# A change to a kernel

A Trainium2 kernel in Tile for eight cores. Each change is traced through the code before it is run; then its result is given, and at the end why.

## The inputs

From the reference program:

~~~python
D_MODEL = 1024
BATCH = 1
SEQ = 512
DEPTH = 1
RET_HEADS = 4
RET_DK = 64
RET_DV = 128
RET_CHUNK = 128
NSA_HEADS = 8
NSA_GROUPS = 2
NSA_HPG = NSA_HEADS // NSA_GROUPS
NSA_DH = 64
CMP_LEN = 32
CMP_STRIDE = 16
CMP_HIDDEN = 128
SLC_LEN = 64
SLC_TOPK = 16
WIN = 512
NSA_QB = 64
D_FF = ((8 * D_MODEL + 3 * 256 - 1) // (3 * 256)) * 256
ROPE_THETA = 10000.0
EPS = 1e-6
NEG = -1e30
FORCE = 1e6
IN_SIZES = (RET_HEADS * RET_DK, RET_HEADS * RET_DK, RET_HEADS * RET_DV, RET_HEADS * RET_DV,
            NSA_HEADS * NSA_DH,
            NSA_GROUPS * NSA_DH, NSA_GROUPS * NSA_DH,
            NSA_GROUPS * NSA_DH, NSA_GROUPS * NSA_DH,
            NSA_GROUPS * NSA_DH, NSA_GROUPS * NSA_DH,
            3 * NSA_HEADS)
IN_COLS = sum(IN_SIZES)
IN_SPLITS = tuple(int(v) for v in np.cumsum(IN_SIZES)[:-1])
MIX_WIDTH = RET_HEADS * RET_DV + NSA_HEADS * NSA_DH
kernel_name = 'hybrid_retention_nsa_block'
_drawn_inputs = setup_float32
def setup_float32(seed: int = 0) -> dict:
    key = jax.random.key(0)
    k = jax.random.split(key, 20)
    def nrm(kk, shape, s):
        return jax.random.normal(kk, shape, jnp.float32) * s
    L, D, DH = DEPTH, D_MODEL, NSA_DH
    return {
        'x': nrm(k[0], (BATCH, SEQ, D), 1.0),
        'c': nrm(k[1], (BATCH, D), 1.0),
        'ln_mix_g': 1.0 + nrm(k[2], (L, D), 0.02),
        'ln_ffn_g': 1.0 + nrm(k[3], (L, D), 0.02),
        'w_ada': nrm(k[4], (L, D, 6 * D), 0.5 * D ** -0.5),
        'b_ada': nrm(k[5], (L, 6 * D), 0.01),
        'w_in': nrm(k[6], (L, D, IN_COLS), D ** -0.5),
        'cmp_pe_k': nrm(k[7], (L, CMP_LEN, DH), 0.02),
        'cmp_w1_k': nrm(k[8], (L, CMP_LEN * DH, CMP_HIDDEN), (CMP_LEN * DH) ** -0.5),
        'cmp_w2_k': nrm(k[9], (L, CMP_HIDDEN, DH), CMP_HIDDEN ** -0.5),
        'cmp_pe_v': nrm(k[10], (L, CMP_LEN, DH), 0.02),
        'cmp_w1_v': nrm(k[11], (L, CMP_LEN * DH, CMP_HIDDEN), (CMP_LEN * DH) ** -0.5),
        'cmp_w2_v': nrm(k[12], (L, CMP_HIDDEN, DH), CMP_HIDDEN ** -0.5),
        'w_out': nrm(k[13], (L, MIX_WIDTH, D), MIX_WIDTH ** -0.5),
        'w_ff_gate': nrm(k[14], (L, D, D_FF), D ** -0.5),
        'w_ff_up': nrm(k[15], (L, D, D_FF), D ** -0.5),
        'w_ff_down': nrm(k[16], (L, D_FF, D), D_FF ** -0.5),
        'ln_final_g': 1.0 + nrm(k[17], (D,), 0.02),
    }
def setup_float32(seed=0):
    import zlib
    import numpy as np
    out = dict(_drawn_inputs(seed))
    spreads = {}
    factors = {'ln_mix_g': 8.0,
     'ln_ffn_g': 8.0,
     'b_ada': 5.059,
     'cmp_pe_k': 8.0,
     'cmp_w1_k': 4.308,
     'cmp_w2_k': 4.128,
     'cmp_pe_v': 51.091,
     'ln_final_g': 8.009}
    for name, (base, spread) in spreads.items():
        noise = np.random.default_rng([zlib.crc32(name.encode()), seed]).standard_normal(out[name].shape)
        drawn = base * np.exp(spread * noise) if base else spread * noise
        out[name] = jnp.asarray(drawn.astype(out[name].dtype))
    for name, factor in factors.items():
        out[name] = (out[name] * factor).astype(out[name].dtype)
    return out
def setup_inputs():
    return {k: jnp.asarray(v).astype(jnp.bfloat16) for k, v in setup_float32(0).items()}
~~~

## The kernel

This version passes the check below. Parts that the changes do not touch are left out, as marked.

~~~python
import contextlib
import numpy as np
import ml_dtypes
from concourse import bass, mybir
from concourse.kernels.custom_comms.operand import DstId, remote_transfer
from concourse.libnrt import PhysicalAddress, get_dma_mask_from_physical, logical_to_physical_core_id
F32 = mybir.dt.float32
BF = mybir.dt.bfloat16
F16 = mybir.dt.float16
ACT = mybir.ActivationFunctionType
ALU = mybir.AluOpType
AX = mybir.AxisListType
G = [list(range(8))]
EPS = 1e-6
S, D, NT = 512, 1024, 4
NEG = -1e30
def input_shard_spec():
    allax = ("core_a", "core_b", "hbm")
    return {
        "x": (None, allax, None),
        "c": (None, allax),
        "w_ada": (None, allax, None),
        "w_ff_gate": (None, None, allax),
        "w_ff_up": (None, None, allax),
        "w_ff_down": (None, allax, None),
    }
def _quad_writes(lg, parity):
    first = lg - lg % 4
    src = logical_to_physical_core_id(lg, parity, trn_type="TRN2")
    taken, writes = 0, []
    for member in range(first, first + 4):
        dst = logical_to_physical_core_id(member, parity, trn_type="TRN2")
        free = get_dma_mask_from_physical(src, dst) & ~taken
        mask = sum(1 << e for e in [e for e in range(16) if free >> e & 1][:4])
        taken |= mask
        writes.append((PhysicalAddress.from_phys(dst), mask))
    return writes
def _root_write(lg, parity):
    src, dst = [logical_to_physical_core_id(c, parity, trn_type="TRN2") for c in (lg, lg - lg % 8)]
    return PhysicalAddress.from_phys(dst), get_dma_mask_from_physical(src, dst)
def _tables():
# ... lines 42 to 46 left out
    P = np.zeros((128, 128))
    for o in range(128):
        if o % 64 < 32:
            P[o + 32, o] = -1.0
        else:
            P[o - 32, o] = 1.0
    eye = np.eye(128)
    idup = np.zeros((128, 128))
    pdup = np.zeros((128, 128))
    for hlf in range(2):
        for top in range(2):
            idup[64 * top:64 * top + 64, 64 * hlf:64 * hlf + 64] = eye[0:64, 0:64]
            pdup[64 * top:64 * top + 64, 64 * hlf:64 * hlf + 64] = P[0:64, 0:64]
    f16 = np.concatenate([eye, P, idup, pdup, np.cos(cang), np.sin(cang),
                          np.cos(ang), np.sin(ang)], 1).astype(np.float16)
    i = np.arange(128)
    mqk = np.where(i[None, :] <= i[:, None], 0.0, NEG)
    t = (np.arange(NT)[None, :] * 128 + i[:, None])
    ce = np.arange(32) * 16 + 31
    cm = np.where((ce[None, None, :] <= t[:, :, None]) & (np.arange(32) < 31), 0.0, NEG).reshape(128, 128)
    tT = np.arange(NT)[:, None, None] * 128 + i[None, None, :]
    cmT = np.where((ce[None, :, None] <= tT) & (np.arange(32) < 31)[None, :, None], 0.0, NEG).reshape(128, 128)
    blk = (i[:, None] // 32 == np.arange(4)[None, :]).astype(np.float64)
    valid = (t >= 31).astype(np.float64)
    two = (i[:, None] % 64 == i[None, :] % 64).astype(np.float64)
    b16 = np.concatenate([eye, two, mqk, mqk.T, cm, cmT, valid, blk], 1).astype(bf)
    lg = np.log(1.0 - 2.0 ** (-5.0 - np.arange(4)))
    dec = np.zeros((8, 128, 256), np.float16)
# ... lines 75 to 79 left out
def kernel(tc, ins, outs):
# ... lines 81 to 91 left out
    mm = nc.tensor.matmul
    act, vec, pool, sync = nc.scalar, nc.vector, nc.gpsimd, nc.sync
    ts, tt, stt = vec.tensor_scalar, vec.tensor_tensor, vec.scalar_tensor_tensor
    with tc.tile_pool(name="sb", bufs=1) as sb, tc.tile_pool(name="wk", bufs=2) as wk, \
            tc.psum_pool(name="pso", bufs=1) as pso, tc.psum_pool(name="ps", bufs=7) as psp, contextlib.ExitStack() as stack, tc.manual_schedule():
        def ps(shape, dt=F32):
            return psp.tile(shape, dt, name="b", tag="b")
        def sbt(shape, dt, name):
            return sb.tile(shape, dt, name=name)
        dsts = {}
        for n, shape, dt in (("ev0", [128, 8, 16], F32), ("eHt0", [128, 8, 320], F16), ("eHt1", [128, 8, 192], F16), ("eD", [128, 4, S], F16),
# ... lines 103 to 106 left out
            dsts[n] = sbt(shape, dt, n)
        vec.memset(dsts["eO0"][:], 0.0)
        pool.memset(dsts["eO1"][:], 0.0)
        cc = stack.enter_context(tc.collective(replica_groups=G, shared_outs=[t[:] for t in dsts.values()], sems=len(dsts) + 6))
        sem = dict(zip([*dsts, "eO2", "eO3", "eO4", "eO5", "eO6", "eO7"], cc.sems))
        arrivals = []
        def settle(eng, names):
            idle = eng.nop()
            for n in names:
                tc.add_manual_dep(idle.ins, n, mybir.DependencyInfo(mybir.DependencyClass.Sync, mybir.DependencyReason.DATA))
        def gather(n, src, pat="R p f -> S p R f", kind="repeat"):
            inc = cc.remote_dma_broadcast_einops(dsts[n][:], src, remote_sem=sem[n], **{kind: pat})
            arrivals.append(cc.wait_inc(sem[n], inc, acquire=[dsts[n][:]]).ins.name)
        def quad_gather(n, src):
            dst = dsts[n]
            for arm in tc.SwitchCoreId([mybir.EngineType.Pool]):
                lg = arm.logical % 128
                cc.remote_dma_fused([
                    remote_transfer(dst_ids=[DstId(rid=pa.rid, pnc=pa.pnc)], dma_engine_mask=mask,
                                    remote_sem=sem[n].sem, src=src, dst=dst[:, lg % 4])
                    for pa, mask in _quad_writes(lg, arm.node_id_4 & 1)])
            arrivals.append(cc.wait_inc(sem[n], 16, acquire=[dst[:]]).ins.name)
        def send_root(pieces):
            total = sum(bin(_root_write(lg, 0)[1]).count("1") for lg in range(8))
            for arm in tc.SwitchCoreId([mybir.EngineType.Pool]):
                lg = arm.logical % 128
                pa, mask = _root_write(lg, arm.node_id_4 & 1)
                for n, dst, src in pieces:
                    cc.remote_dma_fused([remote_transfer(dst_ids=[DstId(rid=pa.rid, pnc=pa.pnc)], dma_engine_mask=mask,
                                                         remote_sem=sem[n].sem, src=src, dst=dst[:, lg % 8])])
                if lg % 8 == 0:
                    for n, dst, _ in pieces:
                        cc.wait_inc(sem[n], total, acquire=[dst])
        def bc(ap, n=64):
            return ap.unsqueeze(2).broadcast_to([128, ap.shape[1], n])
# ... lines 142 to 144 left out
        cfs = sbt([128, 576], F16, "cfs")
        cos = sbt([128, 1024], F16, "cos")
        vr = sbt([64, 128], BF, "vr")
        cbs = sbt([128, 776], BF, "cbs")
        wadav = ins["w_ada"][0]
        act.dma_start(out=xo[:], in_=ins["x"][0])
        sync.dma_start(out=wada[:, 0:2048], in_=wadav[:, 0:2048])
        pid = sync.partition_id()
        vpid = vec.partition_id()
        nmz = sbt([128, NT, 2, 64], BF, "nmz")
        act.dma_start(out=cv[:], in_=ins["c"][0].rearrange("(p o) -> p o", o=1))
        act.dma_start(out=cbs[:, 0:256], in_=cb[:, 0:256])
# ... lines 157 to 160 left out
        act.preload_act_table_set("natural_log_exp_and_others")
        gr, i4, i3, rh = pid // 4, pid % 4, (pid % 4) % 3, pid // 2
        vi4, vg4 = vpid % 4, (vpid // 4) * 4
        win = ins["w_in"][0].rearrange("(k p) c -> p k c", p=128)
        def lw(dst, off, n):
            sync.dma_start(out=dst, in_=win[:, :, bass.ds(off, n)])
        wD = sbt([128, 8, 128], BF, "wD")
        wA = sbt([128, 8, 128], BF, "wA")
# ... lines 169 to 171 left out
        same = sbt([128, 128], BF, "same")
        role = sbt([128, 2], F32, "role")
        lw(wD[:, :, 0:64], gr * 64 + i3 * 128 + ((i3 + 1) // 2) * 128 + 2048, 64)
        lw(wD[:, :, 64:128], gr * 64 + i3 * 128 + ((i3 + 1) // 2) * 256 + 2176, 64)
        sync.dma_start(out=cos[:], in_=cf[:, 576:1600])
        sync.dma_start(out=role[:], in_=crole[bass.ds(i3, 1)].rearrange("o p c -> (o p) c"))
        lw(wA[:, :, 0:64], pid * 64 + 1536, 64)
        lw(wA[:, :, 64:128], rh * 64 + 256, 64)
        al, lo, hi = slice(0, 128), slice(0, 64), slice(64, 128)
        idf, Pf, idd, Pd = cfs[:, 0:128], cfs[:, 128:256], cfs[:, 256:384], cfs[:, 384:512]
        ccos, csin = cfs[:, 512:544], cfs[:, 544:576]
        idb, two, mqk, mkq = cbs[:, 0:128], cbs[:, 128:256], cbs[:, 256:384], cbs[:, 384:512]
        cmq, cmk, valid, blk = cbs[:, 512:640], cbs[:, 640:768], cbs[:, 768:772], cbs[:, 772:776]
        ones = sbt([128, 128], BF, "ones")
        vec.memset(ones[:], 1.0)
        epsc = sbt([128, 1], F32, "epsc")
        vec.memset(epsc[:], EPS)
        vaug = sbt([128, NT, 2, 65], F16, "vaug")
        pool.memset(vaug[:], 1.0)
        kraw = sbt([64, 32], F16, "kraw")
        vc = sbt([128, NT, 65], BF, "vc")
        hidv = sbt([128, 4, 32], F16, "hidv")
        pool.memset(kraw[:], 0.0)
        pool.memset(hidv[:], 0.0)
        pool.memset(nmz[:], 0.0)
        def rstd(out, ms, n, part=128):
            act.activation(out, ms, ACT.Ln, scale=1.0 / n, bias=epsc[0:part])
            act.activation(out, out, ACT.Exp, scale=-0.5)
        pw = pso.tile([128, 8, 64], F32, name="pw", tag="o")
        wsrc = sbt([128, 512], BF, "wsrc")
        pool.memset(wsrc[:], 0.0)
        def warm(n, dst):
            for _ in range(n):
                mm(dst.rearrange("p k t -> p (k t)") if len(dst.shape) == 3 else dst, lhsT=wsrc[:, 0:128], rhs=wsrc[:], start=True, stop=True)
        cc_ = sbt([128, 1], F32, "cc_")
        ce = sbt([128, 1], F32, "ce")
# ... lines 208 to 214 left out
        tt(out=rs[:], in0=ss2[:, 0:1], in1=ss2[:, 1:2], op=ALU.add)
        act.activation(ce[:], cc_[:], ACT.Exp, scale=-1.0)
        rstd(rs[:], rs[:], D, 64)
        ts(out=ce[:], in0=ce[:], scalar1=1.0, scalar2=None, op0=ALU.add)
        vec.reciprocal(out=ce[:], in_=ce[:])
        tt(out=csl[:], in0=ce[:], in1=cc_[:], op=ALU.mult)
        md = sbt([128, 48], F32, "md")
        vT = sbt([128, 64], F32, "vT")
        bT8 = sbt([128, 48], F32, "bT8")
        def mod_part(lo_, hi_):
            n = hi_ - lo_
            mp = ps([128, n])
            for c in range(lo_, hi_):
                mm(mp[:, c - lo_:c - lo_ + 1], lhsT=wada[:, c * 128:c * 128 + 128], rhs=csl[:], start=True, stop=True)
            return mp
        def mod_send(mp, lo_, hi_):
            mo = sbt([128, hi_ - lo_], F32, f"mo{lo_}")
            tt(out=mo[:], in0=mp[:], in1=bT8[:, lo_:hi_], op=ALU.add)
            gather(f"ev{lo_}", mo[:])
            return mo
        def mod_done(lo_, hi_):
            vec.tensor_reduce(out=md[:, lo_:hi_], in_=dsts[f"ev{lo_}"][:].rearrange("p r c -> p c r"), axis=AX.X, op=ALU.add)
        pv = ps([128, 64], BF)
        nc.tensor.transpose(pv[:], vr[:], idb[0:64, 0:64])
        act.activation(vT[:], pv[:], ACT.Copy)
        xn = sbt([64, D], F16, "xn")
        ts(out=xn[:], in0=xo[:], scalar1=rs[:], scalar2=None, op0=ALU.mult)
        wB = sbt([128, 8, 64], BF, "wB")
        pool.tensor_copy(out=wada[0:1, 2048:2049], in_=xn[0:1, 0:1])
        sync.dma_start(out=wada[:, 2048:4096], in_=wadav[:, 2048:4096])
        lw(wB[:, :, :], rh * 64, 64)
        mp1 = mod_part(0, 16)
        ts(out=bT8[:], in0=vT[:, 0:48], scalar1=0.125, scalar2=None, op0=ALU.mult)
        mo0 = mod_send(mp1, 0, 16)
        pt = ps([128, 8, 64], F16)
        for k in range(8):
            nc.tensor.transpose(pt[:, k], xn[:, k * 128:k * 128 + 128], idf[0:64, 0:64])
        xnT = sbt([128, 8, 64], F16, "xnT")
        act.copy(xnT[:], pt[:])
        px = ps([128, 8, 64], BF)
        for k in range(8):
            nc.tensor.transpose(px[:, k], xo[:, k * 128:k * 128 + 128], idb[0:64, 0:64])
        xT = sbt([128, 8, 64], F32, "xT")
        act.copy(xT[:], px[:])
        warm(11, pw[:])
        mod_done(0, 16)
        a1 = sbt([128, 8], F32, "a1")
        stt(out=a1[:], in0=md[:, 8:16], scalar=1.0, in1=vT[:, 48:56], op0=ALU.add, op1=ALU.mult)
        hO = [sbt([128, 5, 64], F16, "hO0"), sbt([128, 3, 64], F16, "hO1")]
        for k in range(5):
            ts(out=hO[0][:, k], in0=xnT[:, k], scalar1=a1[:, k:k + 1], scalar2=md[:, k:k + 1], op0=ALU.mult, op1=ALU.add)
        for k in range(5, 8):
            act.activation(hO[1][:, k - 5], xnT[:, k], ACT.Identity, bias=md[:, k:k + 1], scale=a1[:, k:k + 1])
        eHt = [dsts["eHt0"], dsts["eHt1"]]
        for i in range(2):
            gather(f"eHt{i}", hO[i][:].rearrange("p k t -> p (k t)"))
        wV = sbt([128, 8, 131], BF, "wV")
        wG = sbt([128, 8, 24], BF, "wG")
        wR = sbt([128, 8, 128], BF, "wR")
        dec = sbt([128, 256], F16, "dec")
        w2 = sbt([128, 2, 64], BF, "w2")
        wo = sbt([128, 8, D], BF, "wo")
        vec.tensor_copy(out=wV[0:1, 0, 0:1], in_=hO[1][0:1, 2, 0:1])
        lw(wV[:, :, 0:128], rh * 128 + 512, 128)
        sync.dma_start(out=wG[:], in_=win[:, :, 2816:2840])
        sync.dma_start(out=dec[:], in_=cd[bass.ds(pid, 1)].rearrange("o p q -> (o p) q"))
        for i, n in enumerate(("k", "v")):
            sync.dma_start(out=w1[64 * i:64 * i + 64], in_=ins["cmp_w1_" + n][0][bass.ds(i4 * 512, 512)].rearrange("(l d) h -> d l h", d=64))
        for i, n in enumerate(("k", "v")):
            sync.dma_start(out=pe[:, 64 * i:64 * i + 64], in_=ins["cmp_pe_" + n][0][bass.ds(i4 * 8, 8)])
        sync.dma_start(out=cbs[:, 256:776], in_=cb[:, 256:776])
        rot = sbt([128, 1024], F16, "rot")
        ts(out=rot[:, 0:512], in0=cos[:, 0:512], scalar1=role[:, 0:1], scalar2=role[:, 1:2], op0=ALU.mult, op1=ALU.add)
        ts(out=rot[:, 512:1024], in0=cos[:, 512:1024], scalar1=role[:, 0:1], scalar2=None, op0=ALU.mult)
        def hk(k):
            return eHt[k // 5][:, :, (k % 5) * 64:(k % 5) * 64 + 64]
        jh = vpid % 2
        hh = sbt([128, 8, 8, 32], F16, "hh")
        for i, ks in enumerate((slice(0, 5), slice(5, 8))):
            vec.tensor_copy(out=hh[:, ks].rearrange("p k r i -> p r k i"),
                            in_=eHt[i][:].rearrange("p r (k h i) -> p r k h i", h=2, i=32)[:, :, :, bass.ds(jh, 1)].rearrange("p r k o i -> p r k (o i)"))
        def hkh(k):
            return hh[:, k]
        def proj(w, out, rhs, ks=range(8)):
            for k in ks:
                mm(out, lhsT=w[:, k, :], rhs=rhs(k), start=k == 0, stop=k == 7)
        def muls(p, sl, n, c, s, name):
            raw = sbt([128, n], F16, name + "r")
            t1 = sbt([128, n], F16, name + "1")
            t2 = sbt([128, n], F16, name + "2")
            act.copy(raw[sl], p)
            rv_ = raw[sl]
            t1v, t2v = t1[sl], t2[sl]
            if len(c.shape) == 3:
                rv_, t1v, t2v = [z.rearrange("p (r i) -> p r i", i=32) for z in (rv_, t1v, t2v)]
            tt(out=t1v, in0=rv_, in1=c, op=ALU.mult)
            tt(out=t2v, in0=rv_, in1=s, op=ALU.mult)
            return t1, t2
        vproj_ps = {}
        def vproj(q2):
            p = ps([128, 2, 131])
            vproj_ps[q2] = p
            for qq in range(2):
                q = 2 * q2 + qq
                for k in range(8):
                    for s_ in range(2):
                        mm(p[64 * s_:64 * s_ + 64, qq], lhsT=hk(k)[:, 2 * q + s_], rhs=wV[:, k], start=k == 0, stop=k == 7)
        def vevac(q2):
            p = vproj_ps[q2]
            vec.tensor_copy(out=rv[:, 2 * q2:2 * q2 + 2], in_=p[:, :, 0:128])
            ts(out=den[:, 2 * q2:2 * q2 + 2], in0=p[:, :, 128:131], scalar1=-40.0, scalar2=None, op0=ALU.max)
        rv = sbt([128, NT, 128], BF, "rv")
        den = sbt([128, NT, 3], F32, "den")
        kR = sbt([128, S], F16, "kR")
        qR = sbt([128, 256], F16, "qR")
        qd = sbt([128, S], F16, "qd")
        mD = sbt([128, S], F16, "mD")
        eD = dsts["eD"]
        pD, pA = ps([128, S]), ps([128, S])
        proj(wD, pD[:], hk)
        proj(wA, pA[:], hk)
        pB = ps([128, 256])
        for k in range(8):
            z = slice(64 * (k % 2), 64 * (k % 2) + 64)
            mm(pB[z].rearrange("p (r i) -> p r i", i=32), lhsT=wB[:, k, :], rhs=hkh(k), start=k < 2, stop=k >= 6)
        dr = sbt([128, S], F16, "dr")
        d1 = sbt([128, S], F16, "d1")
        d2 = sbt([128, S], F16, "d2")
        act.copy(dr[:], pD[:])
        tt(out=d1[:], in0=dr[:], in1=rot[:, 0:512], op=ALU.mult)
        tt(out=d2[:], in0=dr[:], in1=rot[:, 512:1024], op=ALU.mult)
        pDr = ps([128, S])
        mm(pDr[:], lhsT=idf, rhs=d1[:], start=True, stop=False)
        mm(pDr[:], lhsT=Pf, rhs=d2[:], start=False, stop=True)
        a1_, a2_ = muls(pA[:], al, S, cos[:, 0:512], cos[:, 512:1024], "ar")
        act.copy(mD[:], pDr[:])
        quad_gather("eD", mD[:])
        vec.tensor_copy(out=wV[:, :, 128:131], in_=wG[:].rearrange("p k (b h) -> p k b h", b=3)[:, :, :, bass.ds(vpid, 1)].rearrange("p k b o -> p k (b o)"))
        cv4 = cos[:].rearrange("p (c r i) -> p c r i", c=2, i=64)
        b1_, b2_ = muls(pB[:], al, 256, cv4[:, 0, :, bass.ds(jh * 32, 32)], cv4[:, 1, :, bass.ds(jh * 32, 32)], "br")
        pool.tensor_copy(out=wR[0:1, 0, 0:1], in_=mD[0:1, 0:1])
        for i, n in enumerate(("k", "v")):
            sync.dma_start(out=w2[:, i], in_=ins["cmp_w2_" + n][0])
        lw(wR[:], rh * 128 + 1024, 128)
        sync.dma_start(out=wada[:, 4096:6144], in_=wadav[:, 4096:6144])
        cS = sbt([128, 32, 8], F16, "cS")
        pQ, pK = ps([128, S]), ps([128, S])
        mm(pQ[:], lhsT=idd[lo], rhs=a1_[lo], start=True, stop=False)
        mm(pK[:], lhsT=idf[hi], rhs=a1_[hi], start=True, stop=False)
        mm(pQ[:], lhsT=Pd[lo], rhs=a2_[lo], start=False, stop=True)
        mm(pK[:], lhsT=Pf[hi], rhs=a2_[hi], start=False, stop=True)
        pp = ps([128, 8], BF)
        vproj(0)
        pq = ps([128, 256])
        mm(pq[:], lhsT=idd, rhs=b1_[:], start=True, stop=False)
        mm(pq[:], lhsT=Pd, rhs=b2_[:], start=False, stop=True)
        nc.tensor.transpose(pp[:], pe[:], idb[0:8, 0:8])
        vproj(1)
        act.activation(qd[:], pQ[:], ACT.Copy, scale=0.125)
        act.copy(kR[hi], pK[hi])
        act.activation(qR[hi], pq[hi], ACT.Copy, scale=0.125)
        vevac(0)
        vec.tensor_copy(out=cS[:, 31], in_=pp[:])
        aT = sbt([128, 640], BF, "aT")
        off = [0, 256, 448, 576]
        rgc = sbt([128, 256], F32, "rgc")
        sgl = sbt([128, 256], F32, "sgl")
        ysq = sbt([128, 256], BF, "ysq")
        yg = sbt([128, 256], F32, "yg")
        yl = sbt([128, 256], F32, "yl")
        mR = sbt([128, 8, 32], BF, "mR")
        eR = dsts["eR"]
        rs0, rs1 = ps([128, 448]), ps([128, 192])
        def rdst(kt):
            n = 256 - 64 * kt
            return rs0[:, off[kt]:off[kt] + n] if kt < 2 else rs1[:, off[kt] - 448:off[kt] - 448 + n]
        def decay(kt):
            n = 256 - 64 * kt
            tt(out=aT[:, off[kt]:off[kt] + n], in0=rdst(kt), in1=dec[:, 0:n], op=ALU.mult)
        for kt in range(NT):
            mm(rdst(kt), lhsT=kR[hi, kt * 128:kt * 128 + 128], rhs=qR[hi, kt * 64:256], start=True, stop=True)
        mo2 = sbt([128, 32], F32, "mo2")
        mp2 = mod_part(16, 32)
        act.copy(mo2[:, 0:16], mp2[:])
        pool.tensor_copy(out=vc[:, :, 64], in_=blk)
        pR = pw[:, 0:4].rearrange("p k t -> p (k t)")
        pY = pw[:, 4:8].rearrange("p k t -> p (k t)")
        prv = pR.rearrange("p (r i) -> p r i", i=32)
        VV = eD[:, 2]
        KK = eD[:, 1]
        CC = eD[:, 0].rearrange("p (m h l) -> p m h l", h=2, l=8)
        vevac(1)
        act.activation(den[:], den[:], ACT.Exp, scale=-1.0)
        vec.tensor_copy(out=cS[:, 0:31], in_=CC[:, bass.ds(vi4 // 2, 31), bass.ds(vi4 % 2, 1)].rearrange("p m o l -> p m (o l)"))
        pc_ = [ps([128, 32]), ps([128, 32])]
        for l in range(8):
            for i in range(2):
                sl = slice(64 * i, 64 * i + 64)
                mm(pc_[i][:], lhsT=w1[sl, l], rhs=cS[sl, :, l], start=l == 0, stop=l == 7)
        hp = sbt([128, 2, 32], F32, "hp")
        for i in range(2):
            act.copy(hp[:, i], pc_[i][:])
        quad_gather("eC", hp[:].rearrange("p i n -> p (i n)"))
        pool.tensor_copy(out=wo[0:1, 0, 0:1], in_=hp[0:1, 0, 0:1])
        sync.dma_start(out=wo[:, 0:4], in_=ins["w_out"][0][0:512].rearrange("(h p) c -> p h c", p=128))
        sync.dma_start(out=wo[:, 4:8], in_=ins["w_out"][0][512:1024].rearrange("(h p) c -> p h c", p=128))
        wg = sbt([128, 8, 352], BF, "wg")
        wu = sbt([128, 8, 352], BF, "wu")
        wd = sbt([128, 3, D], BF, "wd")
        sync.dma_start(out=wg[:], in_=ins["w_ff_gate"][0].rearrange("(k p) c -> p k c", p=128))
        wuv = ins["w_ff_up"][0].rearrange("(k p) c -> p k c", p=128)
        sync.dma_start(out=wu[:, 0:2], in_=wuv[:, 0:2])
        for kt in range(NT):
            decay(kt)
        nm = sbt([128, NT], F32, "nm")
        dg = sbt([128, S], BF, "dg")
        MR = sbt([128, S], BF, "MR")
        rows = {1: lo, 2: hi}
        qs_ = lambda q: slice(q * 128, q * 128 + 128)
        sc = {}
        def scores(qs):
            for b in (1, 2):
                sc[b, qs] = ps([128, 128 * sum(q + 1 for q in qs)])
            o = 0
            for q in qs:
                for b in (1, 2):
                    mm(sc[b, qs][:, o:o + 128 * q + 128], lhsT=qd[rows[b], qs_(q)], rhs=KK[rows[b], 0:128 * q + 128], start=o == 0, stop=False)
                o += 128 * q + 128
            for b in (1, 2):
                o = 0
                for q in qs:
                    o += 128 * q + 128
                    mm(sc[b, qs][:, o - 128:o], lhsT=idb, rhs=mqk, start=False, stop=q == qs[-1])
        def maxima(qs, bs=(1, 2), key=None, o=0):
            for q in qs:
                for b in bs:
                    vec.tensor_reduce(out=nmz[:, q, b - 1, 0:1], in_=sc[b, key or qs][:, o:o + 128 * q + 128], axis=AX.X, op=ALU.max, negate=True)
                o += 128 * q + 128
        def maxrows(qs, eng):
            p = ps([128, 512])
            for i, q in enumerate(qs):
                mm(p[:, 128 * i:128 * i + 128], lhsT=nmz[:, q].rearrange("p b c -> p (b c)"), rhs=idb, start=True, stop=True)
            o = MR[:, 128 * qs[0]:128 * qs[-1] + 128]
            if eng is act:
                act.copy(o, p[:, 0:128 * len(qs)])
            else:
                vec.tensor_copy(out=o, in_=p[:, 0:128 * len(qs)])
            return p
        st, PT, pO = {}, {}, {}
        def scoresT(qs, banks=None):
            for b in (1, 2):
                st[b, qs] = banks[b - 1] if banks else ps([128, 128 * sum(q + 1 for q in qs)])
            o = 0
            for q in qs:
                for kt in range(q + 1):
                    for b in (1, 2):
                        mm(st[b, qs][:, o:o + 128], lhsT=KK[rows[b], qs_(kt)], rhs=qd[rows[b], qs_(q)], start=o == 0, stop=False)
                    o += 128
            for b in (1, 2):
                o = 0
                for q in qs:
                    o += 128 * q + 128
                    mm(st[b, qs][:, o - 128:o], lhsT=idb, rhs=mkq, start=False, stop=False)
        def exps(b, qs):
            e = sbt([128, 128 * sum(q + 1 for q in qs)], BF, f"PT{b}{qs[0]}")
            act.activation(e[:], st[b, qs][:], ACT.Exp)
            PT[b, qs] = e
        def probs(qs, evac=True):
            o = 0
            for q in qs:
                n = q + 1
                for b in (1, 2):
                    mm(st[b, qs][:, o:o + 128 * n].rearrange("p (k q) -> p k q", q=128), lhsT=ones[rows[b]],
                       rhs=MR[rows[b], qs_(q)].unsqueeze(1).broadcast_to([64, n, 128]), start=False, stop=q == qs[-1])
                o += 128 * n
            if evac:
                for b in (1, 2):
                    exps(b, qs)
        def values(qs):
            o = 0
            for q in qs:
                for b in (1, 2):
                    for kt in range(q + 1):
                        mm(pO[q // 2][:, b, q % 2], lhsT=PT[b, qs][:, o + 128 * kt:o + 128 * kt + 128], rhs=vaug[:, kt, b - 1], start=kt == 0, stop=kt == q)
                o += 128 * q + 128
        Q3, Q2, Q1 = (3,), (2,), (0, 1)
        hs = sbt([128, 2, 32], F32, "hs")
        hx = sbt([128, 2, 31], F32, "hx")
        hl = sbt([128, 2, 31], F32, "hl")
        hid = sbt([128, 31], F16, "hid")
        kc1 = sbt([64, 2, 32], F32, "kc1")
        kcT = sbt([64, 32], F16, "kcT")
        pool.memset(kcT[:], 0.0)
        scores(Q3)
        maxima(Q3)
        scores(Q2)
        pvt = ps([128, NT, 128], F16)
        for q in range(NT):
            nc.tensor.transpose(pvt[:, q], VV[:, qs_(q)], idf)
        act.copy(vaug[:, :, :, 0:64], pvt[:].rearrange("p q (b d) -> p q b d", b=2))
        w2r = sbt([128, 64], BF, "w2r")
        pool.tensor_scalar(out=w2r[:, 0:32], in0=w2[:, 0, 32:64], scalar1=-1.0, scalar2=None, op0=ALU.mult)
        pool.tensor_copy(out=w2r[:, 32:64], in_=w2[:, 0, 0:32])
        eC = dsts["eC"]
        h4 = sbt([128, 2, 64], F32, "h4")
        pool.tensor_tensor(out=h4[:], in0=eC[:, 0:2], in1=eC[:, 2:4], op=ALU.add)
        pool.tensor_tensor(out=hs[:].rearrange("p i n -> p (i n)"), in0=h4[:, 0], in1=h4[:, 1], op=ALU.add)
        maxima(Q2)
        for i in range(2):
            ts(out=hx[:, i], in0=hs[:, i, 0:31], scalar1=hs[:, i, 31:32], scalar2=-40.0, op0=ALU.add, op1=ALU.max)
        scoresT(Q3)
        for kt in range(NT):
            n = 256 - 64 * kt
            mm(pY[:, kt * 64:256], lhsT=rv[:, kt], rhs=aT[:, off[kt]:off[kt] + n], start=kt == 0, stop=kt == NT - 1)
        pN = maxrows(Q3, act)[:, 256:512]
        act.activation(ysq[:], pY, ACT.Square)
        scores(Q1)
        mm(pN, lhsT=ones[:], rhs=ysq[:], start=True, stop=True)
        act.activation(hl[:], hx[:], ACT.Exp, scale=-1.0)
        act.activation(hl[:], hl[:], ACT.Ln, bias=1.0)
        act.activation(hl[:], hl[:], ACT.Exp, scale=-1.0)
        probs(Q3)
        act.activation(yl[:], pN, ACT.Ln, scale=1.0 / 128, bias=epsc[:])
        pool.tensor_scalar(out=yl[:], in0=yl[:], scalar1=0.5, scalar2=None, op0=ALU.mult)
        maxrows(Q2, vec)
        tt(out=hid[:], in0=hl[:, 0], in1=hx[:, 0], op=ALU.mult)
        tt(out=hidv[:, :, 0:31], in0=hl[:, 1].unsqueeze(1).broadcast_to([128, 4, 31]), in1=hx[:, 1].unsqueeze(1).broadcast_to([128, 4, 31]), op=ALU.mult)
        proj(wR, prv, hkh)
        maxima((0,), key=Q1)
        ts(out=rgc[:], in0=pR, scalar1=-40.0, scalar2=None, op0=ALU.max)
        maxima((1,), (1,), key=Q1, o=128)
        pk = ps([128, 3, 64])
        mm(pk[0:64, 0, 0:31], lhsT=w2[:, 0], rhs=hid[:], start=True, stop=True)
        mm(pk[0:64, 1, 0:31], lhsT=w2r[:], rhs=hid[:], start=True, stop=True)
        mm(pk[:, 2], lhsT=hidv[:].rearrange("p j c -> p (j c)"), rhs=w2[:, 1], start=True, stop=True)
        scoresT(Q2)
        act.activation(sgl[:], rgc[:], ACT.Exp, scale=-1.0)
        act.activation(sgl[:], sgl[:], ACT.Ln, bias=1.0)
        pool.tensor_tensor(out=yl[:], in0=yl[:], in1=sgl[:], op=ALU.add)
# ... lines 554 to 559 left out
        tt(out=yg[:], in0=rgc[:], in1=pY, op=ALU.mult)
        tt(out=vc[:, :, 0:64], in0=pk[:, 2].unsqueeze(1).broadcast_to([128, NT, 64]), in1=blk.unsqueeze(2).broadcast_to([128, NT, 64]), op=ALU.mult)
        st1 = [ps([128, 384]), ps([128, 384])]
        pc = ps([128, NT, 32])
        pct = ps([128, 128])
        for q in range(NT):
            mm(pc[:, q], lhsT=qd[lo, qs_(q)], rhs=kcT[:], start=q == 0, stop=False)
        for q in range(NT):
            mm(pct[32 * q:32 * q + 32], lhsT=kcT[:], rhs=qd[lo, qs_(q)], start=True, stop=False)
        mm(pc[:].rearrange("p q c -> p (q c)"), lhsT=idb, rhs=cmq, start=False, stop=True)
        mm(pct[:], lhsT=idb, rhs=cmk, start=False, stop=False)
        nmb = sbt([128, NT, 32], BF, "nmb")
        vec.tensor_reduce(out=nm[:], in_=pc[:], axis=AX.X, op=ALU.max, negate=True)
        vec.tensor_copy(out=nmb[:], in_=nm[:].unsqueeze(2).broadcast_to([128, NT, 32]))
        maxrows(Q1, act)
        values(Q3)
        scoresT(Q1, st1)
        mm(pct[:], lhsT=nmb[:].rearrange("p q c -> p (q c)"), rhs=idb, start=False, stop=True)
        probs(Q1, evac=False)
        pcx = sbt([128, 128], BF, "pcx")
        act.activation(pcx[:], pct[:], ACT.Exp)
        exps(1, Q1)
        exps(2, Q1)
        act.activation(yl[:], yl[:], ACT.Exp, scale=-1.0)
        ts(out=den[:], in0=den[:], scalar1=1.0, scalar2=None, op0=ALU.add)
        vec.reciprocal(out=den[:], in_=den[:])
        tt(out=den[:, :, 0], in0=den[:, :, 0], in1=valid, op=ALU.mult)
        values(Q2)
        for h in (1, 0):
            for q in (2 * h, 2 * h + 1):
                mm(pO[h][:, 0, q % 2], lhsT=pcx[:], rhs=vc[:, q], start=True, stop=True)
        mp3 = mod_part(32, 48)
        values(Q1)
        lr = sbt([128, 3, NT], F32, "lr")
        yt = sbt([128, 3, NT, 64], BF, "yt")
        mN = sbt([128, 8, 64], BF, "mN")
        eN = dsts["eN"]
        dn = den[:].rearrange("p q b -> p b q")
        qq = {h: slice(2 * h, 2 * h + 2) for h in (0, 1)}
        for h in (1, 0):
            vec.reciprocal(out=lr[:, :, qq[h]], in_=pO[h][:, :, :, 64])
            tt(out=lr[:, :, qq[h]], in0=dn[:, :, qq[h]], in1=lr[:, :, qq[h]], op=ALU.mult)
            for q in (0, 1):
# ... lines 603 to 605 left out
        gather("eR", mR[:], "R p S f -> S p R f", "rearrange")
        act.copy(mo2[:, 16:32], mp3[:])
        pool.tensor_tensor(out=mo2[:], in0=mo2[:], in1=bT8[:, 16:48], op=ALU.add)
        gather("ev16", mo2[:])
        for h in (1, 0):
            for q in (0, 1):
                pynh = ps([128, 128])
                qi = 2 * h + q
                for b in range(3):
                    for z in (lo, hi):
                        mm(pynh[z], lhsT=yt[:, b, qi], rhs=idb, start=b == 0, stop=b == 2)
                o = mN[:, 2 * qi:2 * qi + 2].rearrange("p s t -> p (s t)")
                if q or h:
                    act.copy(o, pynh[:])
                else:
                    vec.tensor_copy(out=o, in_=pynh[:])
        wbank = ps([128, 512])
        warm(1, wbank[:])
        gather("eN", mN[:], "R p S f -> S p R f", "rearrange")
        pwa = ps([128, 2, 64])
        def pwk(k):
            return pwa[:, k] if k < 2 else pw[:, k]
        mixes = ((slice(0, 2), pwa[:]), (slice(2, 8), pw[:, 2:8]))
        for k in range(8):
            for h in range(4):
                mm(pwk(k), lhsT=wo[:, h, k * 128:k * 128 + 128], rhs=eR[:, 2 * h:2 * h + 2], start=k in (0, 2) and h == 0, stop=False)
        vec.tensor_copy(out=wu[0:1, 2, 0:1], in_=mN[0:1, 0, 0:1])
        sync.dma_start(out=wu[:, 2:5], in_=wuv[:, 2:5])
        sync.dma_start(out=wu[:, 5:8], in_=wuv[:, 5:8])
        mod_done(16, 48)
        ga1, sh2, sc2, ga2 = [md[:, 16 + 8 * i:24 + 8 * i] for i in range(4)]
        sh2h = sbt([128, 8], F16, "sh2h")
        vec.tensor_copy(out=sh2h[:], in_=sh2)
        pb = ps([128, 2, 3])
        def bias(w_, j, fs=(0, 2, 1)):
            for k in range(8):
                for f in fs:
                    m = 128 if f < 2 else 96
                    mm(pb[0:m, j, f:f + 1], lhsT=w_[:, k, f * 128:f * 128 + m], rhs=sh2h[:, k:k + 1], start=k == 0 and f == fs[0], stop=k == 7 and f == fs[-1])
        bias(wg, 0, (0, 1))
        a2 = sbt([128, 8], F32, "a2")
# ... lines 647 to 651 left out
        eNp = sbt([128, 4, 64], BF, "eNp")
        act.copy(eNp[hi, 2:4], eN[hi, 5::2])
        vec.tensor_copy(out=eNp[lo], in_=eN[lo, 0::2])
        vec.tensor_copy(out=eNp[hi, 0:2], in_=eN[hi, 1:4:2])
        wx = sbt([128, 8, 128], BF, "wx")
        pool.tensor_copy(out=wx[:, :, 0:96], in_=wg[:, :, 256:352])
        act.copy(wx[:, :, 96:128], wu[:, :, 320:352])
        opid = nc.partition_id(engines=[mybir.EngineType.SP, mybir.EngineType.Activation])
        tt(out=xa[:, 2:8], in0=xT[:, 2:8], in1=bc(a2[:, 2:8]), op=ALU.mult)
        for ks in (range(0, 2), range(2, 8)):
            for h in range(4):
                for k in ks:
                    mm(pwk(k), lhsT=wo[:, 4 + h, k * 128:k * 128 + 128], rhs=eNp[:, h], start=False, stop=k == ks[-1] and h == 3)
        h2 = [sbt([128, 8, 32], BF, f"h2{h}") for h in range(2)]
        u = sbt([128, 8, 32], F32, "u")
# ... lines 667 to 675 left out
        sqx = sbt([128, 8, 64], BF, "sqx")
        h0, h1 = slice(0, 4), slice(4, 8)
        for hh, p in mixes:
            tt(out=x1[:, hh], in0=p, in1=bc(ga1[:, hh]), op=ALU.mult)
# ... lines 680 to 687 left out
        fb = sbt([128, 2, 3], F32, "fb")
        vec.tensor_copy(out=fb[:, :, 0:2], in_=pb[:, :, 0:2])
        vec.tensor_copy(out=fb[0:96, :, 2], in_=pb[0:96, :, 2])
        def h2k(k, h):
            if h:
                return eH[3][:, :, 32 * k:32 * k + 32]
            i = max(i for i in range(3) if cuts[i] <= k)
            return eH[i][:, :, 32 * (k - cuts[i]):32 * (k - cuts[i]) + 32]
        def rt(ap):
            return ap.rearrange("p (r t) -> p r t", r=8)
        pgu = {}
        def fmm(h, f, ks):
            for w_, p in zip((wg, wu) if f < 2 else (wx,), pgu[h, f]):
                for k in ks:
                    mm(rt(p[:]), lhsT=w_[:, k, f * 128:f * 128 + 128] if f < 2 else w_[:, k], rhs=h2k(k, h), start=k == 0, stop=k == 7)
        for f in range(3):
            pgu[0, f] = [ps([128, 256]) for _ in range(2 if f < 2 else 1)]
            fmm(0, f, range(0, 2))
        fmm(0, 0, range(2, 8))
# ... lines 707 to 713 left out
        pool.tensor_copy(out=wd[0:1, 0, 0:1], in_=r1[0:1, 0:1])
        sync.dma_start(out=wd[:, 0:2], in_=ins["w_ff_down"][0][0:256].rearrange("(k p) c -> p k c", p=128))
        sync.dma_start(out=wd[0:96, 2], in_=ins["w_ff_down"][0][256:352])
        for q in range(4):
            sync.dma_start(out=gfb[32 * q:32 * q + 32], in_=ins["ln_final_g"][256 * q:256 * q + 256].unsqueeze(0).broadcast_to([32, 256]))
        sync.dma_start(out=same[:], in_=csame[:, :])
        xh = sbt([128, 2, 2, 4, 32], BF, "xh")
        for h in range(2):
            pool.tensor_copy(out=xh[:, h], in_=x1[:].rearrange("p (k g) (h t) -> p h g k t", g=2, h=2)[:, h])
        acts = {}
        for h in range(2):
            r_ = rall[h]
            for f in range(3):
                m = 128 if f < 2 else 96
                if h:
                    pgu[1, f] = [pso.tile([128, 256], F32, name="pw2", tag="o"), ps([128, 256])] if f == 0 else [ps([128, 256]) for _ in range(2 if f < 2 else 1)]
# ... lines 730 to 740 left out
                gs = wk.tile([128, 256], F32, name="fgs")
                us = wk.tile([128, 256], F32, name="fus")
                sl = wk.tile([128, 256], F32, name="fsl")
# ... lines 744 to 758 left out
        bank = {}
        for i, (h, ks) in enumerate(parts):
            mF = sbt([128, 8, len(ks), 32], BF, f"mF{i}")
            def evac(k):
                src = bank[h, k].rearrange("p (s t) -> p s t", t=32)
                o = mF[:, :, ks.index(k)]
                if (h, k) in on_vec:
                    ts(out=o, in0=src, scalar1=ga2[:, k:k + 1], scalar2=None, op0=ALU.mult)
                else:
                    act.activation(o, src, ACT.Copy, scale=ga2[:, k:k + 1])
            if i == 2:
                act.preload_act_table_set("natural_log_exp_and_others")
            for j, k in enumerate(ks):
# ... lines 772 to 776 left out
                elif not second:
                    b_ = pso.tile([128, 256], F32, name="pw3", tag="o") if (h, k) == (0, 7) else ps([128, 256])
# ... lines 779 to 793 left out
        def total(h, g, pieces):
            mm(y[h, g][:], lhsT=xh[:, h, g].rearrange("p k t -> p (k t)"), rhs=idb, start=True, stop=False)
            for r in range(8):
                for i, p1 in pieces:
                    mm(y[h, g][0:p1], lhsT=eF[i][:, r], rhs=idb, start=False, stop=r == 7)
        def squares(h, g):
            with nc.allow_low_precision(reason="bf16 partial sums of squares"):
                act.activation(sj[:, h, g], y[h, g][:], ACT.Square, scale=1.0 / 32, accum_out=ss[:, h, g:g + 1])
        def gained(h, g):
            tt(out=yg2[:, h, 128 * g:128 * g + 128], in0=y[h, g][:], in1=gfb[:, 128 * g:128 * g + 128], op=ALU.mult)
        def sums(h):
            for g in range(2):
                mm(pp3[:, h:h + 1], lhsT=same[:], rhs=ss[:, h, g:g + 1], start=g == 0, stop=g == 1)
        def finished(h):
            r2 = sbt([128, 1], F32, f"r2{h}")
            rstd(r2[:], pp3[:, h:h + 1], 1)
            ts(out=mO[:, h], in0=yg2[:, h], scalar1=r2[:], scalar2=None, op0=ALU.mult)
# ... lines 811 to 832 left out
        def store(eng, h, q):
            eng.dma_start(out=ov[h, q], in_=dsts[f"eO{h}"][32 * q:32 * q + 32])
# ... lines 835 to 840 left out
~~~

## The check

Each version is built for the chip and then run in the instruction-level simulator with its race detector on. The run must end, and the outputs must be finite and agree with the reference within bounds. A version can fail by a data race, a semaphore race, a deadlock, NaN or inf, wrong values, a read of memory that it has not written, or a refusal by the build. The simulator fills memory that was never written with NaN and refuses most reads of bytes that still belong to an earlier tile. Tile gives a tile its slot at its first write; tiles of one tag take their slots in the order in which the code first writes them, while other ready work may be reordered; a deadlock over slots is found when the kernel is built.

## Change 1, to the kernel above

~~~diff
--- before.py
+++ after.py
@@ -333,20 +333,20 @@
         pD, pA = ps([128, S]), ps([128, S])
         proj(wD, pD[:], hk)
         proj(wA, pA[:], hk)
-        pB = ps([128, 256])
-        for k in range(8):
-            z = slice(64 * (k % 2), 64 * (k % 2) + 64)
-            mm(pB[z].rearrange("p (r i) -> p r i", i=32), lhsT=wB[:, k, :], rhs=hkh(k), start=k < 2, stop=k >= 6)
         dr = sbt([128, S], F16, "dr")
         d1 = sbt([128, S], F16, "d1")
         d2 = sbt([128, S], F16, "d2")
         act.copy(dr[:], pD[:])
         tt(out=d1[:], in0=dr[:], in1=rot[:, 0:512], op=ALU.mult)
         tt(out=d2[:], in0=dr[:], in1=rot[:, 512:1024], op=ALU.mult)
+        a1_, a2_ = muls(pA[:], al, S, cos[:, 0:512], cos[:, 512:1024], "ar")
         pDr = ps([128, S])
         mm(pDr[:], lhsT=idf, rhs=d1[:], start=True, stop=False)
         mm(pDr[:], lhsT=Pf, rhs=d2[:], start=False, stop=True)
-        a1_, a2_ = muls(pA[:], al, S, cos[:, 0:512], cos[:, 512:1024], "ar")
+        pB = ps([128, 256])
+        for k in range(8):
+            z = slice(64 * (k % 2), 64 * (k % 2) + 64)
+            mm(pB[z].rearrange("p (r i) -> p r i", i=32), lhsT=wB[:, k, :], rhs=hkh(k), start=k < 2, stop=k >= 6)
         act.copy(mD[:], pDr[:])
         quad_gather("eD", mD[:])
         vec.tensor_copy(out=wV[:, :, 128:131], in_=wG[:].rearrange("p k (b h) -> p k b h", b=3)[:, :, :, bass.ds(vpid, 1)].rearrange("p k b o -> p k (b o)"))
@@ -391,11 +391,6 @@
         def decay(kt):
             n = 256 - 64 * kt
             tt(out=aT[:, off[kt]:off[kt] + n], in0=rdst(kt), in1=dec[:, 0:n], op=ALU.mult)
-        for kt in range(NT):
-            mm(rdst(kt), lhsT=kR[hi, kt * 128:kt * 128 + 128], rhs=qR[hi, kt * 64:256], start=True, stop=True)
-        mo2 = sbt([128, 32], F32, "mo2")
-        mp2 = mod_part(16, 32)
-        act.copy(mo2[:, 0:16], mp2[:])
         pool.tensor_copy(out=vc[:, :, 64], in_=blk)
         pR = pw[:, 0:4].rearrange("p k t -> p (k t)")
         pY = pw[:, 4:8].rearrange("p k t -> p (k t)")
@@ -403,8 +398,6 @@
         VV = eD[:, 2]
         KK = eD[:, 1]
         CC = eD[:, 0].rearrange("p (m h l) -> p m h l", h=2, l=8)
-        vevac(1)
-        act.activation(den[:], den[:], ACT.Exp, scale=-1.0)
         vec.tensor_copy(out=cS[:, 0:31], in_=CC[:, bass.ds(vi4 // 2, 31), bass.ds(vi4 % 2, 1)].rearrange("p m o l -> p m (o l)"))
         pc_ = [ps([128, 32]), ps([128, 32])]
         for l in range(8):
@@ -424,14 +417,20 @@
         sync.dma_start(out=wg[:], in_=ins["w_ff_gate"][0].rearrange("(k p) c -> p k c", p=128))
         wuv = ins["w_ff_up"][0].rearrange("(k p) c -> p k c", p=128)
         sync.dma_start(out=wu[:, 0:2], in_=wuv[:, 0:2])
-        for kt in range(NT):
-            decay(kt)
         nm = sbt([128, NT], F32, "nm")
         dg = sbt([128, S], BF, "dg")
         MR = sbt([128, S], BF, "MR")
         rows = {1: lo, 2: hi}
         qs_ = lambda q: slice(q * 128, q * 128 + 128)
         sc = {}
+        def masked(banks, qs, mask, last):
+            for first in (True, False):
+                o = 0
+                for q in qs:
+                    o += 128 * q + 128
+                    for b in (1, 2):
+                        z = rows[b if first else 3 - b]
+                        mm(banks[b, qs][:, o - 128:o], lhsT=idb[z], rhs=mask[z], start=False, stop=last and not first and q == qs[-1])
         def scores(qs):
             for b in (1, 2):
                 sc[b, qs] = ps([128, 128 * sum(q + 1 for q in qs)])
@@ -440,11 +439,7 @@
                 for b in (1, 2):
                     mm(sc[b, qs][:, o:o + 128 * q + 128], lhsT=qd[rows[b], qs_(q)], rhs=KK[rows[b], 0:128 * q + 128], start=o == 0, stop=False)
                 o += 128 * q + 128
-            for b in (1, 2):
-                o = 0
-                for q in qs:
-                    o += 128 * q + 128
-                    mm(sc[b, qs][:, o - 128:o], lhsT=idb, rhs=mqk, start=False, stop=q == qs[-1])
+            masked(sc, qs, mqk, True)
         def maxima(qs, bs=(1, 2), key=None, o=0):
             for q in qs:
                 for b in bs:
@@ -470,11 +465,7 @@
                     for b in (1, 2):
                         mm(st[b, qs][:, o:o + 128], lhsT=KK[rows[b], qs_(kt)], rhs=qd[rows[b], qs_(q)], start=o == 0, stop=False)
                     o += 128
-            for b in (1, 2):
-                o = 0
-                for q in qs:
-                    o += 128 * q + 128
-                    mm(st[b, qs][:, o - 128:o], lhsT=idb, rhs=mkq, start=False, stop=False)
+            masked(st, qs, mkq, False)
         def exps(b, qs):
             e = sbt([128, 128 * sum(q + 1 for q in qs)], BF, f"PT{b}{qs[0]}")
             act.activation(e[:], st[b, qs][:], ACT.Exp)
@@ -506,7 +497,16 @@
         kcT = sbt([64, 32], F16, "kcT")
         pool.memset(kcT[:], 0.0)
         scores(Q3)
+        for kt in range(NT):
+            mm(rdst(kt), lhsT=kR[hi, kt * 128:kt * 128 + 128], rhs=qR[hi, kt * 64:256], start=True, stop=True)
+        mo2 = sbt([128, 32], F32, "mo2")
+        mp2 = mod_part(16, 32)
+        act.copy(mo2[:, 0:16], mp2[:])
+        vevac(1)
+        act.activation(den[:], den[:], ACT.Exp, scale=-1.0)
         maxima(Q3)
+        for kt in range(NT):
+            decay(kt)
         scores(Q2)
         pvt = ps([128, NT, 128], F16)
         for q in range(NT):
~~~

### Trace

1. The diff, hunk by hunk.
 - Hunk 1: the `pB` block (tag "b", partition halves of one bank) moves after `pDr`; `muls(pA...)` moves before `pDr`.
 - Hunk 2: the `rdst` matmuls (`rs0`, `rs1`), `mo2` and `mp2` leave their place.
 - Hunk 3: `vevac(1)` and the `den` Exp leave their place.
 - Hunk 4: the `decay` loop leaves; `masked` is added.
 - Hunks 5 and 6: the mask matmuls of `scores` and `scoresT` go from K=128 to two K=64 passes.
 - Hunk 7: the removed work returns around `maxima(Q3)`.
 No semaphore or shape of a stored tile changes.

2. Hunk 1, order. First writes of tag "b" go from pD, pA, pB, pDr to pD, pA, pDr, pB. `pB` reads `wB` and `hh`; both are written above it. `muls` reads `pA`, complete after `proj(wA...)`, and `cos`. Its results `a1_`, `a2_` are first read at `mm(pQ[:], ...)`, well below. ScalarE now runs the copy of `pD`, the copy of `pA`, then the copy of `pDr`. Could ScalarE block `pDr`? `pDr` needs `d1` and `d2` from VectorE, which need only `dr`, and the `pA` copy waits only for TensorE work already issued. `pB` is still read only by the later `muls(pB[:]...)`. This hunk closes.

3. Hunks 2, 3 and 7, names. `rs0` and `rs1` are made by the unmoved `rs0, rs1 = ps([128, 448]), ps([128, 192])`, and take slots at their first write, now after `scores(Q3)`. `mo2` is next written at `act.copy(mo2[:, 16:32], mp3[:])`, far below. `aT` is written by `decay` after `maxima(Q3)` and first read by the `pY` matmuls after `scoresT(Q3)`. `rv[:, 2:4]` comes from `vevac(1)`, before the same matmuls. `den` is complete (`vevac(0)`, then `vevac(1)`) before the Exp over all of it, and the `+1.0` step comes later. Every moved write still precedes its first reader.

4. Slots, seven of them. After the change the first writes run: vproj(1)'s tile, pc_[0], pc_[1], sc[1,Q3], sc[2,Q3], rs0, rs1, mp2, then sc[.,Q2]. vproj(1)'s tile is now held until `vevac(1)`, after `mp2`. The two `pc_` tiles are released by `act.copy(hp[:, i], pc_[i][:])`, earlier in the code. At `mp2` the live tiles are vproj(1), two sc, rs0, rs1 and mp2: six. Is there a cycle if `mp2` had to take vproj(1)'s slot anyway? Its release is `vevac(1)` on VectorE, behind the `cS` copy, and neither needs `mp2` or the matmuls just before it. Before `scores(Q2)`, `vevac(1)`, `act.copy(mo2...)`, `maxima(Q3)` and `decay` give back all six. Q2 takes two, `pvt` one, st[.,Q3] two. No cycle over slots appears.

5. Engine order for the moved work. VectorE: `cS`, `vevac(1)`, `maxima(Q3)`, `decay`, then `maxima(Q2)`. ScalarE: `hp` copies, `mo2` copy, `den` Exp. TensorE: `pc_`, scores(Q3) with masks, rs0/rs1, mp2, scores(Q2). `quad_gather("eC", ...)` waits on every member's `hp`, which depends on `cS`, `w1` and `pc_`; none of the moved instructions stands before it. The cross-core wait therefore gains no new dependence; if anything, `hp` comes sooner.

6. `masked`, arithmetic. `idb[lo]` is [64,128], rows 0 to 63 of the identity; with `mask[lo]` it yields mask rows 0 to 63 on output partitions 0 to 63 and zeros on 64 to 127. `idb[hi]` with `mask[hi]` yields the other half. The entries 0 and the bf16 of -1e30 are finite, so zero products stay zero. For b=1 pass one uses `rows[1]` = lo and pass two `rows[2]` = hi; for b=2 it is hi, then lo. Each bank gets each half once, so the sum is the old mask. Both operands share start partition 0 or 64, as the existing `qd[rows[b], ...]` operands do.

7. `masked`, columns and flags. Q3: o=512, columns 384 to 511. Q2: o=384, columns 256 to 383. Q1: q=0 gives o=128, columns 0 to 127; q=1 gives o=384, columns 256 to 383. These match the old code and are the diagonal blocks. The score matmuls before it set the bits of these columns with `start=o == 0` only on the bank's first, so the masks add. For `scores`, `stop` falls on the last q of pass two for each b; for `scoresT`, `last` is False and `probs` still carries the stop.

8. Row tiles. Is there a moment when two row tiles write one bank? The Trainium skill's PSUM page says that TensorE writes from different row tiles into one bank × quadrant collide if simultaneous, and Tile's queue order alone does not guard that. The old K=128 mask occupied all rows; the new one does put lo and hi into the same bank, so this needs hand timing.

9. Q3, by hand. Order: lo→bank1 and hi→bank2 (512 columns each), lo→bank1 and hi→bank2 (128 each), then hi→bank1, lo→bank2 (128 each). Banks are distinct tiles. The first hi→bank1 uses the same rows as the hi→bank2 just before it, so it streams after that one. The TensorE page of the Trainium skill says matmuls start and end in program order. The lo→bank1 mask lies before hi→bank2 and has the same length, so its writes end no later. The final lo→bank2 cannot start before hi→bank1 starts, which is after hi→bank2 has streamed. In flight together at any time are lo→1 with hi→2, or hi→1 with lo→2: never one bank twice.

10. Q1, middle and last trips. Pass one: lo→1, hi→2, lo→1, hi→2. Pass two: hi→1, lo→2, hi→1, lo→2. The only switch is between the fourth and fifth matmul, with hi→2 then hi→1 on the same rows, as in step 9. Had pass two begun with b=2, lo→2 would follow hi→2 directly and could overlap; the loop's fixed order (1, 2) avoids that.

11. Exit from `masked`. The last pair is hi→1, lo→2, and the next write to an st bank is `probs` with lo→1, hi→2. For Q3 the K=128 `pY` matmuls lie between. For Q1 the K=128 `mm(pct[:], lhsT=nmb...)` lies between. For Q2, lines 554 to 559 are left out, so what stands between is not seen. After `scores(Q3)` come the rs matmuls on hi rows, into other tiles. sc banks get no later TensorE write before their `maxima` readers.

12. Weighing. The moves keep writers before readers and stay within seven slots. The riskiest new access is hi→bank1 in pass two against the lo→bank1 mask of pass one; the line `z = rows[b if first else 3 - b]`, together with in-order matmuls, keeps the two apart. A residual risk is that the race detector demands an explicit order across row tiles, which would show as a PSUM bank conflict. The forecast is a pass.

Verdict before the run: it passes the check (chance of passing: 72 in 100).

### Result

The version failed with a data race.

~~~text
concourse.bass_interp.WorkerRaceCondition: Worker process crashed during simulation: 2 (exit code 1), 3 (exit code 1), 4 (exit code 1), 5 (exit code 1), 6 (exit code 1)
Worker 2 raised bass_rust.PsumBankConflict: PSUM bank conflict (core 1): PE WRITE(b_1526) and the earlier PE WRITE(b_1526) both use PSUM bank 6, partitions 0-31, and nothing orders them: the earlier instruction is PE instruction #320 and engine PE is only synchronized with PE instructions through #218. PSUM collision: two Tensor Engine matmuls from different row tiles (stationary operands at SBUF partitions 0 and 64, tiling mode 64x128) write the same PSUM bank quadrant (partitions 0-127 and 0-127) without ordering. The PE array runs different row tiles of one tiling mode concurrently; on trn2 [cut]
Prior Instruction I-1530 :  PE Matmult wait:S[DMAHW7_88]>=48 out=[dt.float32@b_1526_set+384:[[512, 128], [1, 128]]] in=[dt.bfloat16@cbs_139_set+256:[[776, 64], [1, 128]], dt.bfloat16@cbs_139_set:[[776, 64], [1, 128]]] start_tensor_calc=False stop_tensor_calc=False tile_size=(64, 128) tile_position=(0, 0) ldweights=False  layer=timed_kernel
Current Instruction I-1532 :  PE Matmult out=[dt.float32@b_1526_set+384:[[512, 128], [1, 128]]] in=[dt.bfloat16@cbs_139_set+49920:[[776, 64], [1, 128]], dt.bfloat16@cbs_139_set+49664:[[776, 64], [1, 128]]] start_tensor_calc=False stop_tensor_calc=True tile_size=(64, 128) tile_position=(64, 0) ldweights=False  update:S[PE_88]+=3 layer=timed_kernel
Prior Instruction Traceback:
File "kernel.py", line 499, in kernel
scores(Q3)
File "kernel.py", line 442, in scores
masked(sc, qs, mqk, True)
File "kernel.py", line 433, in masked
mm(banks[b, qs][:, o - 128:o], lhsT=idb[z], rhs=mask[z], start=False, stop=last and not first and q == qs[-1])
Current Instruct
~~~

## Why change 1 failed

Another version passed the same check. Against the failing version (the hunks that bear on the fault; 5 others are left out):

~~~diff
--- before.py
+++ after.py
@@ -423,14 +428,6 @@
         rows = {1: lo, 2: hi}
         qs_ = lambda q: slice(q * 128, q * 128 + 128)
         sc = {}
-        def masked(banks, qs, mask, last):
-            for first in (True, False):
-                o = 0
-                for q in qs:
-                    o += 128 * q + 128
-                    for b in (1, 2):
-                        z = rows[b if first else 3 - b]
-                        mm(banks[b, qs][:, o - 128:o], lhsT=idb[z], rhs=mask[z], start=False, stop=last and not first and q == qs[-1])
         def scores(qs):
             for b in (1, 2):
                 sc[b, qs] = ps([128, 128 * sum(q + 1 for q in qs)])
@@ -439,7 +436,11 @@
                 for b in (1, 2):
                     mm(sc[b, qs][:, o:o + 128 * q + 128], lhsT=qd[rows[b], qs_(q)], rhs=KK[rows[b], 0:128 * q + 128], start=o == 0, stop=False)
                 o += 128 * q + 128
-            masked(sc, qs, mqk, True)
+            for b in (1, 2):
+                o = 0
+                for q in qs:
+                    o += 128 * q + 128
+                    mm(sc[b, qs][:, o - 128:o], lhsT=idb, rhs=mqk, start=False, stop=q == qs[-1])
         def maxima(qs, bs=(1, 2), key=None, o=0):
             for q in qs:
                 for b in bs:
@@ -465,7 +466,11 @@
                     for b in (1, 2):
                         mm(st[b, qs][:, o:o + 128], lhsT=KK[rows[b], qs_(kt)], rhs=qd[rows[b], qs_(q)], start=o == 0, stop=False)
                     o += 128
-            masked(st, qs, mkq, False)
+            for b in (1, 2):
+                o = 0
+                for q in qs:
+                    o += 128 * q + 128
+                    mm(st[b, qs][:, o - 128:o], lhsT=idb, rhs=mkq, start=False, stop=False)
         def exps(b, qs):
             e = sbt([128, 128 * sum(q + 1 for q in qs)], BF, f"PT{b}{qs[0]}")
             act.activation(e[:], st[b, qs][:], ACT.Exp)
~~~

The fault is in `masked`, at the `mm(banks[b, qs][:, o - 128:o], lhsT=idb[z], rhs=mask[z], ...)` line. It splits one K=128 mask matmul into two K=64 passes, so a single PSUM bank receives rows `lo` and rows `hi`.

For `scores(Q3)` the tail is lo→bank 1, hi→bank 2, hi→bank 1, lo→bank 2. The message pairs I-1530 (`tile_position=(0, 0)`) with I-1532 (`tile_position=(64, 0)`). Both write `b_1526_set+384`, and nothing orders them: prior #320, synchronized only through #218.

The rule is in the message and on the PSUM page of the Trainium skill: different row tiles may not access one bank at the same time, and software must synchronize them.

In the passing kernel each score bank took one row half, plus K=128 masks with full `idb`; no bank took both halves. The three hunks shown delete `masked` and restore those masks, which is a cure.

On a chip, overlapping writes of this kind are measured to raise the collision error or give wrong sums. Whether hi→bank 2 on the same rows keeps this pair apart in time is not run and not settled by the skill, so harm is unclear.

The trace in hindsight. Step 9 went wrong: "In flight together at any time are lo→1 with hi→2, or hi→1 with lo→2: never one bank twice." It turned the shared `hi` rows and "matmuls start and end in program order" into non-overlap of PSUM writes. Program order only says that the earlier matmul starts and ends first, and the rule cited in step 8 asks for synchronization by software. Step 10 repeats the inference for Q1. Step 11 lets K=128 matmuls stand as separators.

Step 8 had the right question, but its conclusion "so this needs hand timing" was the wrong turn, since the rule it cites asks for synchronization. Step 12 repeats step 9 where it says that in-order matmuls keep the two apart; it named the very failure but ranked it as residual. The printed line `z = rows[b if first else 3 - b]` shows it before any run: each `banks[b, qs]` gets both 0-63 and 64-127 stationary rows, with no wait or other engine between. The moves, names and slots in steps 2 to 5 hold up against the printed code.

To carry over. When a K=128 matmul is split into K=64 halves, list for each PSUM bank the stationary rows that write it. Two row tiles of one tiling mode in one bank and quadrant need a synchronization that can be pointed to, not a timing argument from TensorE's program order.
